# A change to a kernel

A Trainium2 kernel in raw Bass. Each change is traced through the code before it is run; then its result is given, and at the end why.

## The inputs

From the reference program:

~~~python
D_MODEL = 2048
BATCH = 1
SEQ = 512
DEPTH = 1
NORM_EPS = 1e-6
SSD_D_INNER = D_MODEL
SSD_HEAD_DIM = 64
SSD_N_HEADS = SSD_D_INNER // SSD_HEAD_DIM
SSD_D_STATE = 128
SSD_N_GROUPS = 8
SSD_CONV_WIDTH = 4
SSD_CONV_DIM = SSD_D_INNER + 2 * SSD_N_GROUPS * SSD_D_STATE
SSD_CHUNK = 128
HG_D = D_MODEL
HG_N_HEADS = 16
HG_K_DIM = HG_D // HG_N_HEADS
HG_V_DIM = HG_D // HG_N_HEADS
HG_KEY_TOTAL = HG_N_HEADS * HG_K_DIM
HG_VAL_TOTAL = HG_N_HEADS * HG_V_DIM
HG_CHUNK = 64
PEER_HEADS = 8
PEER_N_KEYS = 128
PEER_N_EXPERTS = PEER_N_KEYS * PEER_N_KEYS
PEER_TOPK = 16
PEER_D_QUERY = 256
PEER_D_HALF = PEER_D_QUERY // 2
PEER_TOKEN_BLOCK = 128
IN_SIZES = (SSD_D_INNER, SSD_CONV_DIM, SSD_N_HEADS, HG_KEY_TOTAL, HG_KEY_TOTAL, HG_VAL_TOTAL, HG_D, D_MODEL, D_MODEL)
IN_DIM = SSD_D_INNER + SSD_CONV_DIM + SSD_N_HEADS + 2 * HG_KEY_TOTAL + HG_VAL_TOTAL + HG_D + 2 * D_MODEL
kernel_name = 'hybrid_ssd_hgrn2_peer_block'
_drawn_inputs = setup_inputs
def setup_inputs(seed: int = 0) -> dict:
    key = jax.random.key(seed)
    ks = jax.random.split(key, 24)
    f32 = jnp.float32
    nrm = lambda k, shp, sc: jax.random.normal(k, shp, f32) * sc
    dt0 = jnp.exp(jax.random.uniform(ks[5], (DEPTH, SSD_N_HEADS), f32, np.log(1e-3), np.log(1e-1)))
    return {
        'x': jax.random.normal(ks[0], (BATCH, SEQ, D_MODEL), f32),
        'norm_mix_w': 1.0 + nrm(ks[1], (DEPTH, D_MODEL), 0.02),
        'w_in': nrm(ks[2], (DEPTH, D_MODEL, IN_DIM), D_MODEL ** -0.5),
        'ssd_conv_w': nrm(ks[3], (DEPTH, SSD_CONV_WIDTH, SSD_CONV_DIM), SSD_CONV_WIDTH ** -0.5),
        'ssd_conv_b': nrm(ks[4], (DEPTH, SSD_CONV_DIM), 0.02),
        'ssd_dt_bias': dt0 + jnp.log(-jnp.expm1(-dt0)),
        'ssd_a_log': jnp.log(jax.random.uniform(ks[6], (DEPTH, SSD_N_HEADS), f32, 1.0, 16.0)),
        'ssd_d': 1.0 + nrm(ks[7], (DEPTH, SSD_N_HEADS), 0.1),
        'ssd_norm_w': 1.0 + nrm(ks[8], (DEPTH, SSD_D_INNER), 0.02),
        'hg_lb': nrm(ks[9], (DEPTH + 1, HG_KEY_TOTAL), 0.1),
        'hg_norm_w': 1.0 + nrm(ks[10], (DEPTH, HG_V_DIM), 0.02),
        'w_ssd_br': nrm(ks[11], (DEPTH, SSD_D_INNER, D_MODEL), SSD_D_INNER ** -0.5),
        'w_hg_br': nrm(ks[12], (DEPTH, HG_D, D_MODEL), HG_D ** -0.5),
        'w_out': nrm(ks[13], (DEPTH, D_MODEL, D_MODEL), D_MODEL ** -0.5),
        'norm_ffn_w': 1.0 + nrm(ks[14], (DEPTH, D_MODEL), 0.02),
        'peer_w_q': nrm(ks[15], (DEPTH, D_MODEL, PEER_HEADS * PEER_D_QUERY), D_MODEL ** -0.5),
        'peer_sub_keys': nrm(ks[16], (DEPTH, PEER_HEADS, 2, PEER_N_KEYS, PEER_D_HALF), PEER_D_HALF ** -0.5),
        'peer_u': nrm(ks[17], (DEPTH, PEER_N_EXPERTS, D_MODEL), D_MODEL ** -0.5),
        'peer_v': nrm(ks[18], (DEPTH, PEER_N_EXPERTS, D_MODEL), PEER_HEADS ** -0.5),
        'final_norm_w': 1.0 + nrm(ks[19], (D_MODEL,), 0.02),
    }
def setup_inputs(seed=0):
    import zlib
    import numpy as np
    out = dict(_drawn_inputs(seed))
    spreads = {}
    factors = {'ssd_norm_w': 31.002,
     'hg_lb': 5.271,
     'hg_norm_w': 44.831,
     'final_norm_w': 24.684,
     'norm_ffn_w': 16.513}
    for name, (base, spread) in spreads.items():
        noise = np.random.default_rng([zlib.crc32(name.encode()), seed]).standard_normal(out[name].shape)
        drawn = base * np.exp(spread * noise) if base else spread * noise
        out[name] = __import__('jax').numpy.asarray(drawn.astype(out[name].dtype))
    for name, factor in factors.items():
        out[name] = (out[name] * factor).astype(out[name].dtype)
    return out
~~~

## The kernel

This version passes the check below. Parts that the changes do not touch are left out, as marked.

~~~python
from contextlib import ExitStack, contextmanager
import numpy as np
import concourse.bass as bass
from concourse import mybir
F32 = mybir.dt.float32
F32R = mybir.dt.float32r
U32 = mybir.dt.uint32
ALU = mybir.AluOpType
ACT = mybir.ActivationFunctionType
AX_X = mybir.AxisListType.X
EXP_LN_SET = "natural_log_exp_and_others"
EXP_TANH_SET = "exp_and_others"
P = 128
T = 512
D = 2048
KT = D // P
CH = 128
# ... lines 18 to 21 left out
HPG = SSD_HEADS // SSD_GROUPS
# ... lines 23 to 30 left out
PEER_HEADS = 8
KEYS = 128
TOPK = 16
GT = 32
HK = PEER_HEADS * TOPK
PIECE = 4
OWN = CH
# ... lines 38 to 77 left out
        def sem(name):
            made.append(held.enter_context(nc.semaphore(f"{stage}_{name}")))
            return made[-1]
# ... lines 81 to 88 left out
class Weights:
    def __init__(self, nc, ctx):
        self.sent_gelu = ctx.enter_context(nc.sbuf_tensor("sent_gelu", [P, 2, REST], F32, side="right"))[:]
        with nc.sbuf_tensor("gate_table", [P, 2 * KEYS * GT], F32, side="right") as table:
            self.table = table
        sb = lambda n, s, dt=F32: ctx.enter_context(nc.sbuf_tensor(f"weights_{n}", s, dt, side="right"))[:]
        self.gelu, self.w = sb("gelu", [P, VGROUP, REST]), sb("w", [P, VGROUP, REST])
        self.gate = sb("gate", [P, MADE // GT, VGROUP, GT])
        self.gate_added = sb("gate_added", [P, VGROUP, ADDED])
        self.high0, self.low0 = sb("high0", [P, VGROUP, REST], F32R), sb("low0", [P, VGROUP, REST], F32R)
    def load(self, sp, scratch, g, landed):
        sp.dma_start(self.gelu, scratch["gelu"][ds(VGROUP * g, VGROUP)].rearrange("a p t -> p a t")
                     ).then_inc(landed, 16)
        sp.dma_start(self.gate, scratch["gates"][:, :, ds(VGROUP * g, VGROUP)].rearrange("b i j t -> i b j t")
                     ).then_inc(landed, 16)
        sp.dma_start(self.gate_added, scratch["gates_added"][:, ds(VGROUP * g, VGROUP)]).then_inc(landed, 16)
    def weigh(self, vec):
        by_block = lambda x: x[:, :, 0:MADE].rearrange("p j (b t) -> p j b t", t=GT)
        vec.tensor_tensor(by_block(self.w), by_block(self.gelu), self.gate.rearrange("p b j t -> p j b t"), ALU.mult)
        return vec.tensor_tensor(self.w[:, :, MADE:REST], self.gelu[:, :, MADE:REST], self.gate_added, ALU.mult)
class Sent:
    def __init__(self, nc, ctx, until_mixed):
        sem = lambda n: ctx.enter_context(nc.semaphore(f"sent_{n}"))
        self.box = until_mixed.enter_context(nc.sbuf_tensor("sent_box", [P, 4, T], F32))
        self.y_ssd, self.y_hg, self.mix_s = sem("y_ssd"), sem("y_hg"), sem("mix_s")
# ... lines 114 to 120 stand in the diff
    def __init__(self, nc, ctx, box, into):
        sem = lambda n: ctx.enter_context(nc.semaphore(f"mixed_{n}"))
        self.raw = ctx.enter_context(nc.sbuf_tensor("mixed_raw", [P, 2, PIECE, T], F32))
        self.pairs = self.raw[:].rearrange("p a (b k) t -> p (a b) k t", k=2)
        self.last, (self.high, self.low) = box[:, 2], into
        self.landed = [sem(f"landed{i}") for i in range(4)]
        self.y_landed = {stage: [sem(f"{stage}_y{i}") for i in range(2)] for stage in ("mix_s", "mix_h")}
        self.high_ready, self.low_ready = sem("high_ready"), sem("low_ready")
# ... lines 129 to 131 left out
    def load(self, sp, src, i):
        tiles = slice(2 * i, min(2 * i + 2, KT - 1))
        sp.dma_start(self.pairs[:, i % 4, 0:tiles.stop - tiles.start],
                     src[tiles].rearrange("k p t -> p k t")).then_inc(self.landed[i % 4], 16)
    def split_high(self, nc, act, i):
        count = min(2, KT - 1 - 2 * i)
        act.wait_ge(self.landed[i % 4], 16 * (i // 4) + 16)
        nc.scalar.activation(self.high[:, 2 * i:2 * i + count], self.pairs[:, i % 4, 0:count],
                             ACT.Copy).then_inc(self.high_ready, 1)
    def split_low(self, nc, dve, i):
        count = min(2, KT - 1 - 2 * i)
        tiles = slice(2 * i, 2 * i + count)
        dve.wait_ge(self.high_ready, i + 1)
        nc.vector.tensor_tensor(self.low[:, tiles], self.pairs[:, i % 4, 0:count], self.high[:, tiles].bitcast(F32),
                                ALU.subtract).then_inc(self.low_ready, 1)
class Border:
# ... lines 148 to 150 left out
    def enter(self, engine, ring):
        if self.stage > 0:
            engine.wait_ge(self.left, self.ENGINES * self.stage)
            engine.wait_ge(ring.used, ring.base + 2)
# ... lines 155 to 158 left out
class Ring:
    def __init__(self, nc, ctx):
        sb = lambda n, dt: ctx.enter_context(nc.sbuf_tensor(f"ring_{n}", [P, 2, D], dt))
        sem = lambda n: ctx.enter_context(nc.semaphore(f"ring_{n}"))
        self.handover, self.border = Handover(), Border(nc, ctx)
        self.raw, self.high, self.low = sb("raw", F32), sb("high", F32R), sb("low", F32R)
        self.landed = [sem("landed0"), sem("landed1")]
        self.high_ready, self.low_ready, self.used = sem("high_ready"), sem("low_ready"), sem("used")
        self.base = 0
def load_tile(sp, ring, slot, tile, n):
    sp.wait_ge(ring.low_ready, ring.base + n - 1)
# ... lines 170 to 179 left out
def split_high(nc, act, ring, slot, n, pair):
    act.wait_ge(ring.landed[slot], 16 * pair + (8 * ring.base + 16))
    act.wait_ge(ring.used, ring.base + n + 1)
    nc.scalar.activation(ring.high[:, slot], ring.raw[:, slot], ACT.Copy).then_inc(ring.high_ready, 1)
# ... lines 184 to 191 left out
def product(nc, out, high, low, x_high, x_low, steps=range(KT), tokens=slice(0, T),
            wait_piece=None, wait_low=None):
    def low_step(k):
        return nc.tensor.matmul(out, low[:, k * P:(k + 1) * P], x_high[:, k, tokens], start=False, stop=(k == KT - 1),
                                skip_group_check=True)
    for k in steps:
        if wait_piece is not None and k % PIECE == 0:
            wait_piece(k // PIECE + 1)
        m = slice(k * P, (k + 1) * P)
        nc.tensor.matmul(out, high[:, m], x_high[:, k, tokens], start=(k == 0), stop=False, skip_group_check=True)
        nc.tensor.matmul(out, high[:, m], x_low[:, k, tokens], start=False, stop=False, skip_group_check=True)
        if wait_low is None:
            last = low_step(k)
    if wait_low is not None:
        wait_low()
        for k in steps:
            last = low_step(k)
    return last
def low_of(pe, ring, n):
    return lambda: pe.wait_ge(ring.low_ready, ring.base + n + 1)
def normed_pieces(vec, dve, x, w, rstd, h, scaled, high_done, low_done, steps, turned=None):
# ... lines 213 to 221 left out
def start_stage(nc, dram, ring, x, shared, eps, rstd):
    with ExitStack() as ctx:
        sem = ctx.enter_context(ring.handover.semaphores(nc, "start"))
        squares = ctx.enter_context(nc.sbuf_tensor("start_squares", [P, KT, T], F32))
        mean = ctx.enter_context(nc.psum_tensor("start_mean", [P, T], F32))
        landed = [sem(f"landed{q}") for q in range(4)]
        ones_landed, rest_landed, eps_ready = sem("ones_landed"), sem("rest_landed"), sem("eps_ready")
        squared, paired, summed, logged = sem("squared"), sem("paired"), sem("summed"), sem("logged")
        QUARTER = KT // 4
# ... lines 231 to 268 left out
                    last = nc.tensor.matmul(mean[:], shared["ones"][:], squares[:, q * QUARTER + k],
                                            start=(q == 0 and k == 0), stop=(q == 3 and k == QUARTER // 2 - 1))
            last.then_inc(summed, 1)
        @block.vector
        def _(dve):
            nc.vector.memset(eps, EPS).then_inc(eps_ready, 1)
            for q in range(4):
                first = slice(q * QUARTER, q * QUARTER + QUARTER // 2)
# ... lines 277 to 287 left out
def ssd_stage(nc, dram, ring, sent, h, const, streams, norm_mix_w, in_rstd, sums_dram, y_out, gates_out, following):
    G = SSD_GROUPS
    with ExitStack() as ctx:
        sb = lambda n, s, dt=F32: ctx.enter_context(nc.sbuf_tensor(f"sb_ssd_{n}", s, dt))
        ps = lambda n, s: ctx.enter_context(nc.psum_tensor(f"ssd_{n}", s, F32))
        sem = ctx.enter_context(ring.handover.semaphores(nc, "ssd"))
# ... lines 294 to 306 left out
        mixed = sb("mixed", [P, HPG, CH])
# ... lines 308 to 313 left out
        rstd = in_rstd
# ... lines 315 to 327 left out
        norm_w = sb("norm_w", [P, KT])
        acc = [ps(f"acc{i}", [P, T]) for i in range(2)]
# ... lines 330 to 338 left out
        acc_read = sem("acc_read")
# ... lines 340 to 356 left out
        summed = sem("summed")
# ... lines 358 to 440 left out
        def _(act):
# ... lines 442 to 456 left out
            def rooted_squares(f):
                act.wait_ge(summed, f + 1)
                chain.after(nc.scalar.activation(rstd[:], ps_squares[:], ACT.Ln, bias=const["eps"],
                                                 scale=1.0 / (2 * P)))
                nc.scalar.activation(rstd[:], rstd[:], ACT.Exp, scale=-0.5).then_inc(rooted, 1)
            def body(u, proj, comp, fin, first=False):
                p, f = u - 1, u - 2
                for s in range(SSD_TILES):
# ... lines 465 to 482 left out
                    if early(u, s):
# ... lines 484 to 489 left out
                        nc.scalar.activation(half_tanh[:, i % 2], acc[s % 2][:], ACT.Tanh,
                                             scale=0.5).then_inc(gate_read, 1)
# ... lines 492 to 511 left out
        def _(pe):
            def dt_step(k):
                o = ps_y[0][0:2 * SSD_HEADS]
                nc.tensor.matmul(o, wdt_parts[:, k], h[0][:, k], start=(k == 0), stop=False, skip_group_check=True)
                return nc.tensor.matmul(o, wdt_parts[:, k], h[1][:, k], start=False, stop=(k == KT - 1),
                                        skip_group_check=True)
# ... lines 518 to 559 left out
            def part_b(p, c):
# ... lines 561 to 565 left out
                for head in range(HPG):
# ... lines 567 to 570 left out
                    if c > 0:
                        last = nc.tensor.matmul(o, state[:, head], c_dec[:, head], start=False, stop=True,
                                                skip_group_check=True)
# ... lines 574 to 592 left out
                            last = nc.tensor.matmul(ps_squares[:], const["ones"], y_sq[:, t],
                                                    start=(t == 0), stop=(t == 1))
# ... lines 595 to 821 left out
def hg_stage(nc, dram, ring, sent, h, const, y_out, gates_out, added, following, mixed, y_ssd):
# ... lines 823 to 825 left out
    with ExitStack() as ctx:
        sb = lambda n, s, dt=F32: ctx.enter_context(nc.sbuf_tensor(f"sb_hg_{n}", s, dt))
        ps = lambda n, s: ctx.enter_context(nc.psum_tensor(f"hg_{n}", s, F32))
        sem = ctx.enter_context(ring.handover.semaphores(nc, "hg"))
# ... lines 830 to 833 left out
        norm_w = sb("norm_w", [P, 1])
# ... lines 835 to 856 left out
        ones = sb("ones", [P, P], F32R)
        ones_rounded, sq_rounded, sq_split = sem("ones_rounded"), sem("sq_rounded"), sem("sq_split")
        rstd = sb("rstd", [P, T])
        o_norm, last_tanh = sent.box[:, 2], sent.box[:, 3]
        acc = [ps(f"acc{i}", [P, T]) for i in range(2)]
# ... lines 862 to 875 left out
        acc_read = sem("acc_read")
# ... lines 877 to 888 left out
        squared, summed, rooted = sem("squared"), sem("summed"), sem("rooted")
# ... lines 890 to 955 left out
        def _(act):
# ... lines 957 to 962 left out
            def body(u, proj, comp, fin):
                p, e = u - 1, u - 2
                def next_high(s):
                    n = HG_TILES * u + s
                    split_high(nc, act, ring, (s + 1) % 2, n + 1, 2 * u + (s + 1) // 2)
# ... lines 968 to 1124 left out
        def _(dve):
# ... lines 1126 to 1166 left out
                    ins = vec.tensor_tensor_scan(b[:, tok], const["ones"][:, 0:CH], b[:, tok], 0.0,
                                                 ALU.mult, ALU.add)
# ... lines 1169 to 1208 left out
            def later(x, w, j):
# ... lines 1210 to 1329 left out
def branches_stage(nc, dram, ring, sent, h, y_ssd, y_hg, gates_s, mix_s, mix, pieces):
    with ExitStack() as ctx:
        sb = lambda n, s, dt=F32: ctx.enter_context(nc.sbuf_tensor(f"sb_mix_{n}", s, dt))
        sem = ctx.enter_context(ring.handover.semaphores(nc, "mix"))
        acc = [ctx.enter_context(nc.psum_tensor(f"mix_acc{i}", [P, T], F32)) for i in range(2)]
# ... lines 1335 to 1342 left out
def mix_branch(nc, block, sem, buffers, acc_free, name, w, ring, sent, h, y_src, prior, dst, following, pieces, gates=None,
               split=None, y_next=None):
    y_raw = pieces.raw
    y_high, y_low, before, half_tanh, acc = buffers
    sem_of = lambda n: sem(f"{name}_{n}")
    box = 0 if prior is None else 2
    mixed, gate = sent.box[:, box], sent.box[:, box + 1]
# ... lines 1350 to 1519 left out
    def _(dve):
# ... lines 1521 to 1524 left out
        def low(n):
            dve.wait_ge(ring.high_ready, ring.base + n + 1)
            nc.vector.tensor_tensor(ring.low[:, n % 2], ring.raw[:, n % 2], ring.high[:, n % 2].bitcast(F32),
                                    ALU.subtract).then_inc(ring.low_ready, 1)
        dve.wait_ge(ring.low_ready, ring.base + 1)
        low(1)
        for i in range(KT // PIECE):
# ... lines 1532 to 1535 left out
            nc.vector.tensor_tensor(y_low[:, piece], y_raw[:, i % 2], y_high[:, piece].bitcast(F32),
                                    ALU.subtract).then_inc(y_low_ready, 1)
        low(3)
        def late_body(n):
# ... lines 1540 to 1543 left out
            dve.wait_ge(ring.used, ring.base + n + late + 3)
            dve.wait_ge(stored, 16 * n)
            nc.vector.tensor_tensor(mixed, acc[n % 2][:], gate, ALU.mult).then_inc(mixed_ready, 1)
        def body(n, slot=0, product_at=None, first=False, last=False):
# ... lines 1548 to 1555 left out
            dve.wait_ge(ring.used, ring.base + (2 * n + 4 if product_at is None else product_at + 3))
            if not first:
                dve.wait_ge(stored, 16 * n)
            product_done = nc.vector.tensor_tensor(mixed, acc[1 if product_at is None else slot][:], gate, ALU.mult)
            if prior is None:
                product_done.then_inc(mixed_ready, 1)
            else:
                chain.after(product_done)
                dve.wait_ge(before_landed, 16 * n + 16)
                nc.vector.tensor_tensor(mixed, mixed, before[:], ALU.add).then_inc(mixed_ready, 1)
        for n in range(PAIRS):
            body(n, slot=n, product_at=PAIRS + n, first=n == 0)
        per = 0 if prior is None else 1
        with dve.Fori(PAIRS, late - 1) as n:
# ... lines 1570 to 1572 left out
        body(late - 1, last=split is not None)
        for n in range(late, KT):
            late_body(n)
        if split is not None:
# ... lines 1577 to 1593 stand in the diff
        def _(sp):
            ring.border.enter(sp, ring)
            sp.dma_start(x_mid[:], dram["x_t"]).then_inc(x_landed, 16)
            with sp.Fori(1, KT // 2) as i:
# ... lines 1598 to 1600 left out
            load_ahead(sp, ring, KT, following)
# ... lines 1602 to 1608 left out
        def _(act):
            ring.border.enter(act, ring)
            nc.scalar.preload_act_table_set(EXP_LN_SET)
            for i in range(mixed.AHEAD + 2, mixed.TILES):
                mixed.split_high(nc, act, i)
            nc.scalar.activation(m_high[:, KT - 1], mixed.last, ACT.Copy).then_inc(mixed.high_ready, 1)
            split_high(nc, act, ring, 1, 1, 0)
            def square_of(n, slot):
                act.wait_ge(added, n + 3)
                act.wait_ge(summed, n + 1)
                nc.scalar.activation(square[:, slot], x_mid[:, ds(n, 1)].rearrange("p a t -> p (a t)"),
                                     ACT.Square).then_inc(squared, 1)
            split_high(nc, act, ring, 0, 2, 1)
            square_of(0, 0)
            with act.Fori(1, KT // 2) as i:
# ... lines 1624 to 1630 stand in the diff
            nc.scalar.activation(rstd, rstd, ACT.Exp, scale=-0.5)
            ring.border.leave(act)
        @block.tensor
        def _(pe):
            def project(n, slot):
                pe.wait_ge(ring.high_ready, ring.base + n + 1)
                pe.wait_ge(added, n + 1)
                product(nc, acc[slot][:], ring.high[:, slot], ring.low[:, slot], m_high, m_low,
                        wait_low=low_of(pe, ring, n)).then_inc(ring.used, 1)
            pe.wait_ge(ring.low_ready, ring.base + 1)
            for i in range(mixed.TILES + 1):
                pe.wait_ge(mixed.low_ready, i + 1)
                last = product(nc, acc[0][:], ring.high[:, 0], ring.low[:, 0], m_high, m_low,
# ... lines 1644 to 1654 stand in the diff
            nc.vector.nop().then_inc(added, 2)
            nc.vector.nop().then_inc(summed, 2)
            for i in range(mixed.AHEAD, mixed.TILES):
                mixed.split_low(nc, dve, i)
            dve.wait_ge(mixed.high_ready, mixed.TILES + 1)
            nc.vector.tensor_tensor(m_low[:, KT - 1], mixed.last, m_high[:, KT - 1].bitcast(F32),
                                    ALU.subtract).then_inc(mixed.low_ready, 1)
            dve.wait_ge(x_landed, 16)
            def add(n, s):
                dve.wait_ge(ring.used, ring.base + n + 3)
                x = x_mid[:, ds(n, 1)].rearrange("p a t -> p (a t)")
                nc.vector.tensor_tensor(x, x, acc[s][:], ALU.add).then_inc(added, 1)
            def add_square(n, s):
                dve.wait_ge(squared, n + 1)
                dve.wait_ge(summed, n + 2)
                nc.vector.tensor_tensor(total[:], total[:], square[:, s], ALU.add).then_inc(summed, 1)
            add(0, 0)
# ... lines 1672 to 1689 stand in the diff
        sem = ctx.enter_context(ring.handover.semaphores(nc, "rt"))
        HEADS = PEER_HEADS
        FIRST = 4 * HEADS
        BEFORE = 2 * HEADS
# ... lines 1694 to 1703 left out
        table = weights.table[:].rearrange("p (b j t) -> p b j t", b=2, j=KEYS)
# ... lines 1705 to 1731 left out
        query = carve(2, T)
# ... lines 1733 to 1738 left out
        half_at = carve(NC, TOPK).bitcast(U32)
        half_pos = carve(NC, TOPK)
        hit = pair
        best = carve(NC, PEER_HEADS, TOPK)
# ... lines 1743 to 1749 stand in the diff
        score_done = sem("score_done")
        score_read = sem("score_read")
        gelu_stored = sent.gelu
# ... lines 1753 to 1767 left out
        added = [sem(f"added{i}") for i in range(PEER_HEADS)]
# ... lines 1769 to 1776 left out
        def _(sp):
# ... lines 1778 to 1784 left out
                load_tile(sp, ring, s, one(dram["w_query"][ds(2 * head + s, 1)]), n)
            def load_keys(n, key, slot):
                load_tile(sp, ring, slot, one(dram["u_tiles"][ds(key, 1)]), n)
            def store(n, key, s):
                sp.wait_ge(acc_read, n + 3)
                sp.dma_start(one(scratch["gelu"][ds(key, 1)]), gelu[:, s]).then_inc(gelu_stored[s], 16)
# ... lines 1791 to 1836 left out
            sp.dma_start(in_rows(x), scratch["x_tok"]).then_inc(sent.x_tok, 16)
# ... lines 1838 to 1852 left out
        def _(pool):
            ring.border.enter(pool, ring)
            def fetch(k):
                pool.wait_ge(dotted, k + 1)
                gather(pool, rows, dram["u_rows"], row_of, k, k % SLOTS).then_inc(gathered[k % SLOTS], 16)
            def add_gates(e):
                head = e // TOPK
                if e % TOPK == 0 and head > 0:
                    pool.wait_ge(added[head - 1], 16 * LOTS * TOPK)
                for lot in range(LOTS):
                    pool.indirect_dma_start(scratch["gates_added"].rearrange("i j (t a) -> (i j t) a", a=1),
                                            bass.IndirectOffsetOnAxis(ap=added_at[:, lot, e:e + 1], axis=0),
                                            added_gate[:, lot, e:e + 1], None,
                                            compute_op=ALU.add).then_inc(added[head], 16)
# ... lines 1867 to 1871 left out
                    pool.wait_ge(added_ready, 1)
                add_gates(k)
            ring.border.leave(pool)
        @block.scalar
# ... lines 1876 to 1883 stand in the diff
                    act.wait_ge(tok_stored[k % TOK], 16 * (k // TOK))
                nc.scalar.activation(tok[k % TOK], ps_gate[k % TOK][:], ACT.Copy).then_inc(x_kept, 1)
            def next_high(n, pair, s):
                split_high(nc, act, ring, 1 - s, n + 1, pair + s)
            def activate(n, s, turns):
# ... lines 1889 to 1903 stand in the diff
                    activate(2 * i + (FIRST + s), s, i + HEADS)
            for i in range(FREE_PAIRS):
                if i == EXP_AFTER:
                    act.wait_ge(exp_in, 1)
# ... lines 1908 to 1911 left out
            def ones_of(i, b):
# ... lines 1913 to 1921 left out
                nc.scalar.activation(hot2[:, b % 2], far[:], ACT.Relu, bias=const["ones"][:, 0:1],
                                     scale=-1.0).then_inc(ones_at, 1)
            def gate_block(blk, buf):
                act.wait_ge(table_stored, 16 * blk + 16)
                with act.Fori(0, BLOCK_TURNS) as j:
                    i = blk * BLOCK_TURNS + j
                    for s in range(2):
# ... lines 1929 to 1932 left out
                        for b in range(s * BANKS // 2, (s + 1) * BANKS // 2):
                            act.wait_ge(made, BANKS * i + (b + 1 + BANKS))
                            nc.scalar.activation(
                                table[:, buf, :, ds((j * BANKS + b) * GROUP, GROUP)].rearrange("p j t -> p t j"),
                                ps_gate[b][:].rearrange("p (t j) -> p t j", t=GROUP), ACT.Copy).then_inc(taken, 1)
# ... lines 1938 to 1940 left out
            with act.Fori(FREE_PAIRS + GATE_PAIRS, PAIRS - 1) as i:
                pair(i)
            act.wait_ge(v_weighted, 1)
            nc.scalar.activation(weights.high0, weights.w, ACT.Copy).then_inc(v_split, 1)
            pair(PAIRS - 1)
            split_high(nc, act, ring, 1, KT + KEYS + 1, (KT + KEYS) // 2)
# ... lines 1947 to 1950 left out
        def _(pe):
            nc.tensor.nop().then_inc(score_done, 2)
            def turn_x(k):
                if k >= TOK:
                    pe.wait_ge(x_kept, k - TOK + 1)
                for c in range(NC):
                    last = nc.tensor.transpose(ps_gate[k % TOK][:, c * P:(c + 1) * P], x[:, k, c * P:(c + 1) * P],
                                               const["ident"])
                last.then_inc(x_turned, 1)
# ... lines 1960 to 1972 stand in the diff
                pe.wait_ge(x_kept, KT)
                for k in range(KT):
                    o = ps_gate[k // 4][0:OWN, k % 4 * P:(k % 4 + 1) * P]
                    nc.tensor.matmul(o, h[0][:, k, 0:OWN], ident[:], start=True, stop=False)
                    last = nc.tensor.matmul(o, h[1][:, k, 0:OWN], ident[:], start=False, stop=True)
                last.then_inc(h_turned, 1)
            def project(n, s, tokens=slice(OWN, T)):
                pe.wait_ge(ring.high_ready, ring.base + n + 1)
                pe.wait_ge(acc_read, n + 1)
                def low_and_read():
                    pe.wait_ge(ring.low_ready, ring.base + n + 1)
                    pe.wait_ge(acc_read, n + 2)
                product(nc, acc[s][:, 0:tokens.stop - tokens.start], ring.high[:, s], ring.low[:, s], h[0], h[1],
                        tokens=tokens, wait_low=low_and_read if s == 1 and tokens.start > 0 else low_of(pe, ring, n)
                        ).then_inc(ring.used, 1)
            def match(i, s):
                pe.wait_ge(acc_read, 4 * i + (s + 3))
                pe.wait_ge(score_read, 2 * i + (s + 1))
                for c in range(NC):
                    last = nc.tensor.matmul(ps_score[s][:, c],
                                            query[:, s, c * P:(c + 1) * P],
                                            one_of(keys, 2 * i + s),
                                            start=True, stop=True)
# ... lines 1996 to 2002 stand in the diff
            match(0, 1)
            project(3, 1)
            with pe.Fori(1, HEADS) as i:
                project(4 * i, 0, slice(0, T))
                project(4 * i + 1, 1, slice(0, T))
                match(i, 0)
                project(4 * i + 2, 0)
                match(i, 1)
                project(4 * i + 3, 1)
            for n in range(FIRST, FIRST + 2 * FREE_PAIRS):
                project(n, n % 2)
            pe.wait_ge(gates_ready, 1)
            for a, src in enumerate((chosen[:, 0], chosen[:, 1], best)):
                for c in range(NC):
                    last = nc.tensor.transpose(ps_gate[a][:, c * P:(c + 1) * P],
                                               src[:, c].rearrange("p h k -> p (h k)"), const["ident"])
            last.then_inc(turned, 1)
            with pe.Fori(0, GATE_PAIRS) as i:
# ... lines 2021 to 2030 left out
            with pe.Fori(FREE_PAIRS + GATE_PAIRS, PAIRS) as i:
                for s in range(2):
                    project(2 * i + (FIRST + s), s)
        @block.vector
        def _(dve):
# ... lines 2036 to 2038 left out
            vec.nop().then_inc(acc_read, 2)
            vec.nop().then_inc(score_read, 2)
            vec.nop().then_inc(made, BANKS)
            vec.nop().then_inc(taken, BANKS)
# ... lines 2043 to 2048 stand in the diff
            for a in range(KT // 4):
                ins = vec.tensor_copy(h_tok[0:OWN, a * 4 * P:(a + 1) * 4 * P], ps_gate[a][0:OWN])
            ins.then_inc(h_taken, 1)
# ... lines 2052 to 2063 left out
            for head in range(PEER_HEADS):
                for s in range(2):
                    dve.wait_ge(score_done, 2 * head + s + 3)
                    vec.tensor_copy(score[:, s], ps_score[s][:]).then_inc(score_read, 1)
                    dve.wait_ge(score_read, 2 * head + s + 3)
# ... lines 2069 to 2087 left out
            vec.tensor_tensor(flat, flat, of_rows, ALU.subtract).then_inc(exp_in, 1)
# ... lines 2089 to 2095 left out
            vec.tensor_copy(row_of[0:OWN], dots[0:OWN]).then_inc(own_ready, 1)
# ... lines 2097 to 2166 left out
def output_stage(nc, dram, ring, sent, x_tok, const, scratch, row_of, weight, weights, out):
    with ExitStack() as ctx:
        sb = lambda n, s, dt=F32: ctx.enter_context(nc.sbuf_tensor(f"sb_op_{n}", s, dt))
        sem = ctx.enter_context(ring.handover.semaphores(nc, "op"))
# ... lines 2171 to 2184 left out
        norm_w = sb("norm_w", [P, D])
        spare = sb("spare", [P, HALF])
        sums = sb("sums", [P, NC, 2])
        rstd = sb("rstd", [P, NC])
# ... lines 2189 to 2197 left out
        summed = sem("summed")
# ... lines 2199 to 2241 left out
        def _(act):
# ... lines 2243 to 2264 left out
            for i, c in enumerate(FINISH):
                act.wait_ge(sums_ready, i + 1)
                nc.scalar.activation(rstd[:, c:c + 1], sums[:, c, 0:1], ACT.Ln, bias=const["eps"],
                                     scale=1.0 / D).then_inc(logged, 1)
# ... lines 2269 to 2271 left out
        def _(pe):
# ... lines 2273 to 2292 left out
            def first_half():
                def two_tiles(i, s):
                    o = ps_out[i][:]
                    toks = slice(i // 2 * CH, (i // 2 + 1) * CH)
                    for j in (2 * s, 2 * s + 1):
# ... lines 2298 to 2301 left out
                        last = nc.tensor.matmul(o, high, v_low[s][:, m], start=False, stop=(j == GROUP - 1),
                                                skip_group_check=True)
# ... lines 2304 to 2319 left out
        def _(dve):
# ... lines 2321 to 2351 left out
            def group(g, buf, static):
                for half in range(2):
                    first = static and g == 0
# ... lines 2355 to 2385 left out
            def scale(c):
# ... lines 2387 to 2405 left out
            dve.wait_ge(summed, HK + 4)
# ... lines 2407 to 2421 left out
            scale(1)
            add_output(last, 1, 4, 1)
            scale(2)
# ... lines 2425 to 2427 left out
            sum_of(3)
            scale(0)
            scale(3)
def peer_front(nc, dram, ring, sent, h, const, vecs, scratch, row_of, weight, later, mixed, until_mixed):
# ... lines 2432 to 2442 stand in the diff
    "w_ssd": [SSD_GROUPS * SSD_TILES, P, D], "w_dt": [P, KT, SSD_HEADS],
    "w_hg": [HG_HEADS * HG_TILES, P, D],
    "w_mix_s": [2 * KT, P, D], "w_mix_h": [2 * KT, P, D], "w_out": [KT, P, D], "w_query": [KT, P, D],
# ... lines 2446 to 2450 left out
    "ident": [P, P], "ones": [P, P], "upto": [P, P], "level_mask": [P, CH // 2 + 2 * AHEADS],
    "count": [P, P], "token": [P, 1],
}
def program(nc):
    dram = {n: nc.dram_tensor(n, s, F32, kind="ExternalInput").ap() for n, s in SHAPES.items()}
# ... lines 2456 to 2462 left out
    scratch = {n: nc.dram_tensor(n, s, F32).ap() for n, s in (
        ("gates", [MADE // GT, P, KEYS, GT]), ("gates_added", [KEYS, KEYS, ADDED]), ("gelu", [KEYS, P, REST]), ("x_tok", [P, NC, D]))}
    with ExitStack() as ctx:
        sb = lambda n, s, dt=F32: ctx.enter_context(nc.sbuf_tensor(n, s, dt))
        ctx.enter_context(nc.sbuf_tensor("right_edge", [P, nc.sbuf_top % LINE // 4], F32, side="right"))
        const, eps, vecs, shared = constants(nc, ctx)
        row_of, weight = sb("row_of", [P, HK], U32), sb("own_weight", [P, HK])
        dram["v_rows"] = dram["v_tiles"].rearrange("a p n -> (a p) n")
        with ExitStack() as rings:
            ring = Ring(nc, rings)
            later = ctx.enter_context(ExitStack())
            with nc.Block() as block:
                ring.block = block
                with ExitStack() as products:
                    h = [products.enter_context(nc.sbuf_tensor(f"h_{n}", [P, KT, T], F32R)) for n in ("high", "low")]
                    until_mixed = products.enter_context(ExitStack())
                    sent = Sent(nc, ctx, until_mixed)
                    with ExitStack() as tmp:
                        streams = tmp.enter_context(nc.sbuf_tensor("streams", [P, 3 * SSD_TILES, T], F32))
                        rstd = tmp.enter_context(nc.sbuf_tensor("in_rstd", [P, T], F32))
# ... lines 2483 to 2485 left out
                    mixed = Mixed(nc, until_mixed, sent.box, h)
                    hg_stage(nc, dram, ring, sent, h, const, y_hg, gates_s, scratch["gates_added"], dram["w_mix_s"], mixed, y_ssd)
                    branches_stage(nc, dram, ring, sent, h, y_ssd, y_hg, gates_s, mix_s, mix, mixed)
                    weights, x_tok = peer_front(nc, dram, ring, sent, h, const, vecs, scratch, row_of[:], weight[:], later, mixed,
                                         until_mixed)
                output_stage(nc, dram, ring, sent, x_tok, const, scratch, row_of[:], weight[:], weights, out)
def constants(nc, ctx):
# ... lines 2493 to 2496 left out
    const = {n: shared[n][:] for n in ("ident", "ones", "upto")}
# ... lines 2498 to 2504 left out
def laid_out(inp):
# ... lines 2506 to 2524 left out
    r["w_query"] = tiles_of(a["peer_w_q"][0])
# ... lines 2526 to 2542 left out
    for w in QUARTERS[1:]:
        for j in range(3):
            later = (4 * w * np.arange(CH // (4 * w))[:, None] + np.arange((j + 1) * w, 4 * w)[None]).reshape(1, -1)
# ... lines 2546 to 2557 left out
~~~

## The check

Each version is built for the chip and then run in the instruction-level simulator with its race detector on. The run must end, and the outputs must be finite and agree with the reference within bounds. A version can fail by a data race, a semaphore race, a deadlock, NaN or inf, wrong values, a read of memory that it has not written, or a refusal by the build. The simulator fills memory that was never written with NaN and refuses most reads of bytes that still belong to an earlier tile. The race detector takes semaphore waits and drains, with what follows from them, as order. Queue order serves between TensorE's matmuls and transposes, except in the row-tile case below; on another engine it does not order a compute instruction's write after an earlier compute instruction's read, whatever the distance. It also counts as data races, when nothing orders them, two engines on one PSUM bank and 32-partition quadrant, reads included; two matmuls from different row tiles of one tiling mode into one bank and quadrant; and two Pool instructions in which different Q7 cores both read or both write the same 16 partitions, the cores being counted from each operand's start partition. A wait on an engine's compute instruction covers its earlier compute instructions. Most reads of SBUF or PSUM bytes last written under another tensor's name are refused, padding included.

## Change 1, to the kernel above

~~~diff
--- before.py
+++ after.py
@@ -114,7 +114,7 @@
         self.ssd_gates = [sem("ssd_gates0"), sem("ssd_gates1")]
         self.last_gate = sem("last_gate")
         self.gelu = [sem("gelu0"), sem("gelu1")]
-        self.x_tok = sem("x_tok")
+        self.x_tok, self.query_read = sem("x_tok"), sem("query_read")
 class Mixed:
     TILES = KT // 2
     AHEAD = 4
@@ -1577,17 +1577,18 @@
             ring.border.leave(dve)
     ring.base += TILES
     return mixed_ready
-def out_stage(nc, dram, ring, mixed, x_mid, rstd, const, following):
+def out_stage(nc, dram, ring, sent, mixed, acc, x_mid, norm_w, rstd, const, following):
     with ExitStack() as ctx:
         sb = lambda n, s, dt=F32: ctx.enter_context(nc.sbuf_tensor(f"sb_out_{n}", s, dt))
         sem = ctx.enter_context(ring.handover.semaphores(nc, "out"))
         m_high, m_low = mixed.high, mixed.low
-        acc = [ctx.enter_context(nc.psum_tensor(f"out_acc{i}", [P, T], F32)) for i in range(2)]
         x_landed, added = sem("x_landed"), sem("added")
         square = sb("square", [P, 2, T])
         total = sb("total", [P, T])
         mean = ctx.enter_context(nc.psum_tensor("out_mean", [P, T], F32))
         squared, summed, mean_done, logged = sem("squared"), sem("summed"), sem("mean_done"), sem("logged")
+        freed, weighed_high, weighed_low = sem("freed"), sem("weighed_high"), sem("weighed_low")
+        SQUARE_AT, ADD_AT, MEAN_AT = KT - 4, KT - 6, 4
         w = dram["w_out"]
         block = ring.block
         @block.sync
@@ -1624,7 +1625,16 @@
                 for s in range(2):
                     split_high(nc, act, ring, 1 - s, 2 * i + (s + 1), i + s)
                     square_of(2 * i + (s - 1), 1 - s)
-            square_of(KT - 1, 1)
+            for k in range(KT):
+                if k == SQUARE_AT:
+                    square_of(KT - 1, 1)
+                if k < KT - 1:
+                    act.wait_ge(freed, k + 1)
+                else:
+                    act.wait_ge(ring.used, ring.base + KT + 2)
+                act.wait_ge(added, k + 3)
+                nc.scalar.activation(m_high[:, k], x_mid[:, k], ACT.Copy,
+                                     scale=norm_w[:, k:k + 1]).then_inc(weighed_high, 1)
             act.wait_ge(mean_done, 1)
             nc.scalar.activation(rstd, mean[:], ACT.Ln, bias=const["eps"], scale=1.0 / D).then_inc(logged, 1)
             act.wait_ge(logged, 1)
@@ -1644,11 +1654,24 @@
                                range(2 * i, min(2 * i + 2, KT - 1)) if i < mixed.TILES else range(KT - 1, KT))
             last.then_inc(ring.used, 1)
             project(1, 1)
-            with pe.Fori(1, KT // 2) as i:
+            with pe.Fori(1, KT // 2 - 1) as i:
                 for s in range(2):
                     project(2 * i + s, s)
-            pe.wait_ge(summed, KT + 2)
-            nc.tensor.matmul(mean[:], const["ones"], total[:], start=True, stop=True).then_inc(mean_done, 1)
+            project(KT - 2, 0)
+            pe.wait_ge(ring.low_ready, ring.base + KT)
+            pe.wait_ge(added, KT)
+            for k in range(KT):
+                last = product(nc, acc[1][:], ring.high[:, 1], ring.low[:, 1], m_high, m_low, range(k, k + 1))
+                last.then_inc(freed if k < KT - 1 else ring.used, 1)
+            pe.wait_ge(ring.low_ready, ring.base + KT + 1)
+            pe.wait_ge(added, KT + 1)
+            for k in range(KT):
+                if k == MEAN_AT:
+                    pe.wait_ge(summed, KT + 2)
+                    nc.tensor.matmul(mean[:], const["ones"], total[:], start=True, stop=True).then_inc(mean_done, 1)
+                pe.wait_ge(weighed_low, k + 1)
+                last = product(nc, acc[0][:], ring.high[:, 0], ring.low[:, 0], m_high, m_low, range(k, k + 1))
+                last.then_inc(sent.query_read if k < KT - 1 else ring.used, 1)
         @block.vector
         def _(dve):
             ring.border.enter(dve, ring)
@@ -1672,18 +1695,29 @@
             add(1, 1)
             dve.wait_ge(squared, 1)
             nc.vector.tensor_copy(total[:], square[:, 0]).then_inc(summed, 1)
-            with dve.Fori(1, KT // 2) as i:
+            with dve.Fori(1, KT // 2 - 1) as i:
                 for s in range(2):
                     add(2 * i + s, s)
                     add_square(2 * i + (s - 1), 1 - s)
-            add_square(KT - 1, 1)
+            add(KT - 2, 0)
+            add_square(KT - 3, 1)
+            add_square(KT - 2, 0)
+            for k in range(KT):
+                if k == ADD_AT:
+                    add(KT - 1, 1)
+                if k == SQUARE_AT:
+                    add_square(KT - 1, 1)
+                dve.wait_ge(weighed_high, k + 1)
+                nc.vector.scalar_tensor_tensor(m_low[:, k], x_mid[:, k], norm_w[:, k:k + 1],
+                                               m_high[:, k].bitcast(F32), ALU.mult,
+                                               ALU.subtract).then_inc(weighed_low, 1)
             ring.border.leave(dve)
     ring.base += KT
     ring.border.passed()
 def gather(pool, rows, table, row_of, k, slot):
     return pool.indirect_dma_start(rows[0:OWN, slot], None, table,
                                    bass.IndirectOffsetOnAxis(ap=row_of[0:OWN, k:k + 1], axis=0))
-def route_stage(nc, dram, ring, sent, h, x, norm_w, rstd, const, scratch, row_of, weight, weights, following):
+def route_stage(nc, dram, ring, sent, h, acc, x, norm_w, rstd, const, scratch, row_of, weight, weights, following):
     with ExitStack() as ctx:
         sb = lambda n, s, dt=F32: ctx.enter_context(nc.sbuf_tensor(f"sb_rt_{n}", s, dt))
         ps = lambda n, s: ctx.enter_context(nc.psum_tensor(f"rt_{n}", s, F32))
@@ -1743,7 +1777,6 @@
         total = carve(NC, PEER_HEADS)
         chosen = carve(2, NC, PEER_HEADS, TOPK)
         added_place = carve(LOTS, HK)
-        acc = [ps(f"acc{i}", [P, T]) for i in range(2)]
         ps_score = [ps(f"score{i}", [P, NC, KEYS]) for i in range(2)]
         ps_gate = [ps(f"gate{i}", [P, T]) for i in range(BANKS)]
         acc_read = sem("acc_read")
@@ -1876,8 +1909,13 @@
         def _(act):
             ring.border.enter(act, ring)
             nc.scalar.activation(ident[:], const["ident"], ACT.Copy).then_inc(ident_ready, 1)
+            split_high(nc, act, ring, 1, 1, 0)
             for k in range(KT):
                 act.wait_ge(x_scaled, k + 1)
+                if k < KT - 1:
+                    act.wait_ge(sent.query_read, k + 1)
+                else:
+                    act.wait_ge(ring.used, ring.base + 3)
                 nc.scalar.activation(h[0][:, k], x[:, k], ACT.Copy).then_inc(x_high, 1)
                 act.wait_ge(x_turned, k + 1)
                 if k >= TOK:
@@ -1889,15 +1927,21 @@
                 act.wait_ge(ring.used, ring.base + n + 3)
                 act.wait_ge(gelu_stored[s], 16 * turns + 16)
                 nc.scalar.activation(gelu[:, s], acc[s][:, 0:REST], ACT.Gelu).then_inc(acc_read, 1)
-            with act.Fori(0, HEADS) as i:
+            def head(i, first=False):
                 for s in range(2):
-                    next_high(4 * i + s, 2 * i, s)
-                    act.wait_ge(ring.used, ring.base + 4 * i + (s + 3))
-                    act.wait_ge(score_done, 2 * i + (s + 1))
-                    nc.scalar.activation(query[:, s], acc[s][:], ACT.Copy).then_inc(acc_read, 1)
+                    if not (first and s == 0):
+                        next_high(4 * i + s, 2 * i, s)
+                        act.wait_ge(ring.used, ring.base + 4 * i + (s + 3))
+                        act.wait_ge(score_done, 2 * i + (s + 1))
+                        if first:
+                            act.wait_ge(acc_read, 3)
+                        nc.scalar.activation(query[:, s], acc[s][:], ACT.Copy).then_inc(acc_read, 1)
                 for s in range(2):
                     next_high(4 * i + (2 + s), 2 * i + 1, s)
                     activate(4 * i + (2 + s), s, i)
+            head(0, True)
+            with act.Fori(1, HEADS) as i:
+                head(i)
             def pair(i):
                 for s in range(2):
                     next_high(2 * i + (FIRST + s), i + FIRST // 2, s)
@@ -1960,13 +2004,21 @@
             def project_pieces():
                 for k in range(TURN_AHEAD):
                     turn_x(k)
-                pe.wait_ge(ring.low_ready, ring.base + 1)
-                pe.wait_ge(acc_read, 1)
+                pe.wait_ge(ring.high_ready, ring.base + 2)
+                pe.wait_ge(acc_read, 2)
                 for k in range(KT):
                     if k + TURN_AHEAD < KT:
                         turn_x(k + TURN_AHEAD)
                     pe.wait_ge(x_low, k + 1)
-                    last = product(nc, acc[0][:], ring.high[:, 0], ring.low[:, 0], h[0], h[1], range(k, k + 1))
+                    m = slice(k * P, (k + 1) * P)
+                    nc.tensor.matmul(acc[1][:], ring.high[:, 1, m], h[0][:, k], start=(k == 0), stop=False,
+                                     skip_group_check=True)
+                    nc.tensor.matmul(acc[1][:], ring.high[:, 1, m], h[1][:, k], start=False, stop=False,
+                                     skip_group_check=True)
+                pe.wait_ge(ring.low_ready, ring.base + 2)
+                for k in range(KT):
+                    last = nc.tensor.matmul(acc[1][:], ring.low[:, 1, k * P:(k + 1) * P], h[0][:, k], start=False,
+                                            stop=(k == KT - 1), skip_group_check=True)
                 last.then_inc(ring.used, 1)
             def turn_h():
                 pe.wait_ge(ident_ready, 1)
@@ -1996,7 +2048,6 @@
                 last.then_inc(score_done, 1)
             project_pieces()
             turn_h()
-            project(1, 1, slice(0, T))
             pe.wait_ge(table_stored, 32)
             match(0, 0)
             project(2, 0)
@@ -2043,6 +2094,8 @@
             vec.nop().then_inc(dotted, SLOTS)
             vec.nop().then_inc(dot_kept, SLOTS)
             normed_pieces(vec, dve, x, norm_w, rstd, h, x_scaled, x_high, x_low, range(KT + LAG), x_turned)
+            dve.wait_ge(ring.used, ring.base + 3)
+            vec.tensor_tensor(query[:, 0], acc[0][:], rstd, ALU.mult).then_inc(acc_read, 1)
             for s in range(2):
                 dve.wait_ge(gelu_stored[s], 16)
             dve.wait_ge(h_turned, 1)
@@ -2432,11 +2485,13 @@
     following = [half_pair(dram["v_tiles"], slice(2 * s, 2 * s + 2), 0) for s in range(2)]
     x_mid = later.enter_context(nc.sbuf_tensor("x_mid_front", [P, KT, T], F32, side="right"))
     rstd = later.enter_context(nc.sbuf_tensor("ffn_rstd", [P, T], F32, side="right"))
-    out_stage(nc, dram, ring, mixed, x_mid, rstd[:], const, dram["w_query"])
-    until_mixed.close()
-    weights = Weights(nc, later)
-    route_stage(nc, dram, ring, sent, h, x_mid[:], vecs["norm_ffn_w"], rstd[:], const, scratch, row_of, weight, weights,
-                following)
+    with ExitStack() as ctx:
+        acc = [ctx.enter_context(nc.psum_tensor(f"front_acc{i}", [P, T], F32)) for i in range(2)]
+        out_stage(nc, dram, ring, sent, mixed, acc, x_mid, vecs["norm_ffn_w"], rstd[:], const, dram["w_query"])
+        until_mixed.close()
+        weights = Weights(nc, later)
+        route_stage(nc, dram, ring, sent, h, acc, x_mid[:], vecs["norm_ffn_w"], rstd[:], const, scratch, row_of, weight,
+                    weights, following)
     return weights, in_rows(x_mid[:])
 SHAPES = {
     "x_t": [P, KT, T], "norm_mix_w": [P, KT], "norm_ffn_w": [P, KT], "final_norm_w": [P, D],
~~~

### Trace

1. The diff, in order.
- `Sent` gains `query_read`.
- `out_stage` takes `sent`, `acc` and `norm_w`, drops its own acc banks, and gains `freed`, `weighed_high` and `weighed_low`.
- ACT writes weighted x_mid into `m_high` (h[0]).
- PE takes tile 15 step by step, then query tile 0 (n=16) in `acc[0]`, with the mean matmul inside.
- DVE peels its loop and writes `m_low` (h[1]).
- `route_stage` receives `acc`. ACT splits tile 1 early and guards h[0] with `query_read`. `head` is peeled.
- PE's `project_pieces` works tile 1 in `acc[1]`, and `project(1, 1, ...)` goes.
- DVE writes `query[:, 0]` as acc[0] times rstd.
- `peer_front` owns `front_acc0/1`.

2. Ring counts. `used` stands at base+2 at entry and project(n) leaves base+n+3. Tile 15 leaves base+18, equal to ACT's `ring.base + KT + 2`. Query tile 0 leaves base+19, which is the new base+3. The waits on `low_ready` are base+16 for n=15 and base+17 for n=16, so both are n+1. ACT's loop at i=7 splits highs 15 and 16, the latter after used >= base+17 (tile 14 done). The low of tile 16 is in left-out lines. The old route waited for new base+1 while splitting only tile 1 onward on ACT.

3. Are the acc banks free? `added` starts at 2 and add(n) leaves n+3. Tile 15 waits added >= 16 (add 13 done, acc[1] free). The query tile waits 17 (add 14 done, acc[0] free). DVE's Fori now runs i=1..6, ending with add(13) and add_square(12). Then come add(14), add_square(13) and add_square(14), and in the k loop add(15) at k=10 and add_square(15) at k=12. Every n occurs once.

4. Can ACT overwrite m_high while it is read? Tile 15 step k issues high·high, high·low and low·high, and the last increments `freed`. ACT waits freed >= 1 at k=0, 8 at k=7, 15 at k=14, and used base+18 at k=15. Tile 14 is earlier on PE, and the Trainium skill's PSUM page ("MATMULs start and complete in program order") covers it. DVE writes m_low[k] after weighed_high >= k+1, which follows `freed`. x_mid[k] is complete at added >= k+3. Closed.

5. Is there a cycle in the new tail? DVE at k=10 needs weighed_high 10 already, then used base+18, which PE reaches without any weighed value. ACT at k=12 needs added 18 (DVE k=10) and summed >= 16 (17 already), and raises squared to 16. DVE at k=12 needs squared 16, and ACT squares before its own k=12 copy. Summed becomes 18. PE at query k=4 waits summed 18 and then issues the mean. ACT waits `mean_done` only after all 16 copies. No arrow returns.

6. Values and operands. ACT gives round(x*w) to F32R; DVE gives x*w minus that high part, taken as F32. Both are SBUF operands with a [P,1] scalar, forms the Trainium skill allows. The query sum over k is linear, so a factor rstd per token may follow it. `rstd` is [P,T], with tokens on the free axis as in acc[0]. ACT writes rstd before its `leave`, and DVE reads it after entering route. The product is correct. The mean sits in its own bank, so its start leaves acc[0]'s written bits alone.

7. Route overwrites h while PE still reads it for the query. ACT waits `query_read` >= k+1 for k=0..14, and used >= new base+3 for k=15. DVE's low writes follow `x_high` inside `normed_pieces`. Ring slot 0 high for tile 2 waits used >= base+3. Slot 1 high for tile 1 waits base+2, which is tile 15 done. Closed.

8. `acc_read`. The nop gives 2. DVE waits used base+3 and raises it to 3. ACT, in `head(0, True)`, skips s=0, does next_high(1,0,1) = tile 2 into slot 0, waits used base+4 and acc_read >= 3, and raises it to 4. The two incrementers are therefore ordered. match(0,0) waits 3 and match(0,1) waits 4; project(2) waits 3; project(3) waits 4, then 5 from the Gelu. PE's writes into acc[1] for tile 1 follow DVE's add(15), since PE has already seen summed 18 through squared 16.

9. Tile 1 on PE: waits high_ready base+2, which ACT gives before its k loop, then x_low per piece, then low_ready base+2, then 16 low steps. Start only at k=0, stop at the last low. `turn_h` now follows the low wait. Does tile 1's low split lie behind `dve.wait_ge(h_turned, 1)`? The instructions that split lows in route are in left-out lines. No printed line places that split there.

10. turn_x(15) reads x_mid[15], and PE's summed >= 18 wait covers add(15). Bank reuse: two front banks, then `out_mean`, replaced by score0. ACT reads mean before `leave`, and match waits on values made after entry.
PE reads `total` at query k=4, and `mean_done` precedes ACT's `leave`. `Weights` and route buffers may then take the freed bytes. The remaining query matmuls read only ring and h.

11. `Border.enter` waits `ring.used >= ring.base + 2`, which tile 15 satisfies while PE may still have waits on `weighed_low` ahead. If the handover clears or reuses out-stage semaphores at that border, those waits are exposed. Its deciding lines are left out. `query_read`, used across stages, is in `Sent`. The other out semaphores have their last PE use before `mean_done`, or before ACT's waits on `freed`.

12. Weighing. The printed counts, buffers and arithmetic all close. The riskiest new access is route's write of h[0][:, k] under the running query product, closed by `act.wait_ge(sent.query_read, k + 1)`. What remains are three unseen places: tile 16's low split, clearing of `weighed_low` at the border, and tile 1's low split relative to h_turned. None is shown failing, so the forecast is a pass with some reserve for a semaphore fault.

Verdict before the run: it passes the check (chance of passing: 66 in 100).

### Result

The version passed the check.

## Why change 1 passed

A near version read memory that it had not written, or went out of bounds:

~~~text
RuntimeError: Attempt to read data for psum tensor rt_acc0 (id: 23) accessed memory that's potentially conflicting with
  - out_acc0 (line 1585, 
~~~

From that version to this one:

~~~diff
--- before.py
+++ after.py
@@ -1578,10 +1578,9 @@
     ring.base += TILES
     return mixed_ready
-def out_stage(nc, dram, ring, sent, mixed, x_mid, norm_w, rstd, const, following):
+def out_stage(nc, dram, ring, sent, mixed, acc, x_mid, norm_w, rstd, const, following):
     with ExitStack() as ctx:
         sb = lambda n, s, dt=F32: ctx.enter_context(nc.sbuf_tensor(f"sb_out_{n}", s, dt))
         sem = ctx.enter_context(ring.handover.semaphores(nc, "out"))
         m_high, m_low = mixed.high, mixed.low
-        acc = [ctx.enter_context(nc.psum_tensor(f"out_acc{i}", [P, T], F32)) for i in range(2)]
         x_landed, added = sem("x_landed"), sem("added")
         square = sb("square", [P, 2, T])
@@ -1719,5 +1718,5 @@
     return pool.indirect_dma_start(rows[0:OWN, slot], None, table,
                                    bass.IndirectOffsetOnAxis(ap=row_of[0:OWN, k:k + 1], axis=0))
-def route_stage(nc, dram, ring, sent, h, x, norm_w, rstd, const, scratch, row_of, weight, weights, following):
+def route_stage(nc, dram, ring, sent, h, acc, x, norm_w, rstd, const, scratch, row_of, weight, weights, following):
     with ExitStack() as ctx:
         sb = lambda n, s, dt=F32: ctx.enter_context(nc.sbuf_tensor(f"sb_rt_{n}", s, dt))
@@ -1779,5 +1778,4 @@
         chosen = carve(2, NC, PEER_HEADS, TOPK)
         added_place = carve(LOTS, HK)
-        acc = [ps(f"acc{i}", [P, T]) for i in range(2)]
         ps_score = [ps(f"score{i}", [P, NC, KEYS]) for i in range(2)]
         ps_gate = [ps(f"gate{i}", [P, T]) for i in range(BANKS)]
@@ -2488,9 +2486,11 @@
     x_mid = later.enter_context(nc.sbuf_tensor("x_mid_front", [P, KT, T], F32, side="right"))
     rstd = later.enter_context(nc.sbuf_tensor("ffn_rstd", [P, T], F32, side="right"))
-    out_stage(nc, dram, ring, sent, mixed, x_mid, vecs["norm_ffn_w"], rstd[:], const, dram["w_query"])
-    until_mixed.close()
-    weights = Weights(nc, later)
-    route_stage(nc, dram, ring, sent, h, x_mid[:], vecs["norm_ffn_w"], rstd[:], const, scratch, row_of, weight, weights,
-                following)
+    with ExitStack() as ctx:
+        acc = [ctx.enter_context(nc.psum_tensor(f"front_acc{i}", [P, T], F32)) for i in range(2)]
+        out_stage(nc, dram, ring, sent, mixed, acc, x_mid, vecs["norm_ffn_w"], rstd[:], const, dram["w_query"])
+        until_mixed.close()
+        weights = Weights(nc, later)
+        route_stage(nc, dram, ring, sent, h, acc, x_mid[:], vecs["norm_ffn_w"], rstd[:], const, scratch, row_of, weight,
+                    weights, following)
     return weights, in_rows(x_mid[:])
 SHAPES = {
~~~

The version passes because the query product's accumulator keeps one name across both stages. Out-stage PE fills `acc[0]` with query tile 0, and route-stage DVE reads it in `vec.tensor_tensor(query[:, 0], acc[0][:], rstd, ALU.mult)`. Both use `front_acc0`, allocated once in `peer_front` by `nc.psum_tensor(f"front_acc{i}", [P, T], F32)` and held open over both calls. The read waits for `ring.used` at `ring.base + 3`, the count raised by the last step of that product.

The near version allocated `out_acc{i}` in `out_stage` and `rt_acc{i}` again in `route_stage`. Its message says a read of `rt_acc0` touched memory potentially conflicting with `out_acc0`. The reading instruction is not printed; likely it is DVE's multiply, the first route read of `acc[0]`. The deciding rule is the check's: most reads of bytes last written under another tensor's name are refused. The original kernel also had two names, but there route's own `product` wrote `acc[0]` before ACT read it.

The other main risk, route overwriting `h` under the running query product, is closed by `act.wait_ge(sent.query_read, k + 1)` and, for k=15, by the wait on `ring.used`.

The trace in hindsight. The forecast was right. Step 7 closed the overwrite of `h`. The name risk was only touched: step 1 notes "`peer_front` owns `front_acc0/1`", and no step tests who wrote `acc[0]` under that name before DVE's read. Step 2 left tile 16's low split to left-out lines. Steps 9 and 11 also rested on left-out lines, tile 1's low split relative to `h_turned` and semaphore clearing at the border; the pass settles all three for the simulator, not for the chip.

To carry over. When a change moves a PSUM product into an earlier stage and leaves its read in a later one, check that both go through one tensor allocation that stays open across the two stages.
